# Conditioned transformer stack with local attention, S5 state-space layer and gated FFNs

A Trainium2 kernel in Tile, and a series of changes to it. Each change is traced through the code, then its result is given.

The kernel keeps the activations `h` transposed in SBUF and runs attentions, MLPs, an S5 layer and convolutional FFNs on them in turn. The tensor engine does most of the projections with operands split into a high and a low float32r part; the vector and scalar engines do norms, softmax and evacuations, and GpSimd the arithmetic of `s5_f_step` and the additions in `bias_load`. In each attention `run_chains` traces a chain's `pre` and score, its transposition `lag` passes later, and one `finish` per two chains; `pre` carries the next pair's projections and, in the first attention, the `s5_f_step` calls. Tags with a fixed number of slots order reuse: a tile takes its slot at its first write, and the slot passes on when all accesses to the earlier tile are done. The `actp` tags oh0 to oh7 and ol0 to ol7 are shared by the attention outputs `oT`, the MLP hidden tiles and the `spare` tiles of the S5 operators.

## The inputs

The reference program's inputs, by name, type and shape:

~~~text
x: float32 [1, 256, 1024]
c: float32 [1, 1024]
ctx: float32 [1, 256, 1024]
c_ctx: float32 [1024]
ada_w: float32 [2, 1024, 6144]
ada_b: float32 [2, 6144]
g_mix: float32 [2, 1024]
g_mlp: float32 [2, 1024]
mlp_w1: float32 [2, 1024, 4096]
mlp_w2: float32 [2, 4096, 1024]
na_wqkv: float32 [1, 1024, 3072]
na_q_gain: float32 [1, 64]
na_k_gain: float32 [1, 64]
na_rpb: float32 [1, 16, 15, 31]
na_wo: float32 [1, 1024, 1024]
swa_wqkv: float32 [1, 1024, 1536]
swa_q_gain: float32 [1, 64]
swa_k_gain: float32 [1, 64]
swa_sink: float32 [1, 16]
swa_wo: float32 [1, 1024, 1024]
a_norm_2: float32 [1, 1024]
a_w_in_2: float32 [1, 1024, 1024]
a_lam_re_2: float32 [1, 64, 64]
a_lam_im_2: float32 [1, 64, 64]
a_b_re_2: float32 [1, 64, 64, 16]
a_b_im_2: float32 [1, 64, 64, 16]
a_c_re_2: float32 [1, 64, 16, 64]
a_c_im_2: float32 [1, 64, 16, 64]
a_d_2: float32 [1, 1024]
a_log_dt_2: float32 [1, 64]
a_w_glu_2: float32 [1, 1024, 2048]
kv_norm_2: float32 [1024]
w_kv_2: float32 [1024, 2048]
k_norm_2: float32 [64]
b_norm_2: float32 [1, 1024]
b_w_q_2: float32 [1, 1024, 1024]
b_q_norm_2: float32 [1, 64]
b_w_o_2: float32 [1, 1024, 1024]
ffn_norm_2: float32 [2, 1024]
ffn_w_up_2: float32 [2, 1024, 5632]
ffn_conv_w_2: float32 [2, 3, 2816]
ffn_conv_b_2: float32 [2, 2816]
ffn_w_down_2: float32 [2, 2816, 1024]
~~~

## The kernel

This version passes the check below. Parts that the changes do not touch are left out, as marked.

~~~python
from contextlib import ExitStack
import numpy as np
import concourse.bass as bass
import concourse.tile as tile
from concourse import mybir
F32 = mybir.dt.float32
F32R = mybir.dt.float32r
AF = mybir.ActivationFunctionType
ALU = mybir.AluOpType
AX = mybir.AxisListType
PSUM = bass.MemoryType.PSUM
DRAM = bass.MemoryType.DRAM
D = 1024
KT = 8
NEG = -1e30
EPS = 1e-6
_CL = {}
def _layout():
    off = 0
    for name, n in (("id", 128), ("flip", 128), ("ones", 128), ("nam", 64), ("rc", 128),
                    ("rs", 128), ("sw0", 128), ("sw1", 128), ("hq", 2), ("dm", 16), ("eps", 1),
                    ("sel", 512)):
        _CL[name] = (off, off + n)
        off += n
    return off
_NC = _layout()
def constants():
    c = np.zeros((128, _NC), np.float32)
    def put(name, a):
        s, e = _CL[name]
        c[:, s:e] = a
# ... lines 32 to 64 left out
    return c
def build(tc, I, out, dbg=None):
    with ExitStack() as ctx:
        _build(ctx, tc, I, out, dbg)
def _build(ctx, tc, I, out, dbg):
    nc = tc.nc
    V, A, G, T = nc.vector, nc.scalar, nc.gpsimd, nc.tensor
    MUL, ADD, SUB = ALU.mult, ALU.add, ALU.subtract
# ... lines 73 to 75 left out
    const = ctx.enter_context(tc.tile_pool(name="const", bufs=1))
    rawp = ctx.enter_context(tc.tile_pool(name="rawp", bufs=4))
    dram = ctx.enter_context(tc.tile_pool(name="dram", bufs=1, space=DRAM))
    actp = ctx.enter_context(tc.tile_pool(name="actp", bufs=1))
    tmp = ctx.enter_context(tc.tile_pool(name="tmp", bufs=4))
    last = [None]
    def mark(name):
        if dbg is not None and "mark" in dbg:
            dbg["mark"].append((name, last[0].ins.name))
    def act(o, i, f, bias=None, scale=None, acc=None):
        kw = {}
        if bias is not None:
# ... lines 88 to 92 left out
        last[0] = A.activation(out=o, in_=i, func=f, **kw)
    def tt(o, a, b, op, e=None):
        (e or V).tensor_tensor(out=o, in0=a, in1=b, op=op)
    def stt(o, a, s, b, op0, op1):
        V.scalar_tensor_tensor(out=o, in0=a, scalar=s, in1=b, op0=op0, op1=op1)
    def ts(o, a, s1, op0, s2=None, op1=None, e=None):
        e = e or V
        if s2 is None:
            e.tensor_scalar(out=o, in0=a, scalar1=s1, scalar2=None, op0=op0)
        else:
            e.tensor_scalar(out=o, in0=a, scalar1=s1, scalar2=s2, op0=op0, op1=op1)
    def cp(o, i):
        V.tensor_copy(out=o, in_=i)
    def tmp_tile():
        return tmp.tile([128, 512], F32, tag="t", name="t")
    psum = {}
    def psum_pools(stack, **bufs):
        psum.clear()
        for tag, n in bufs.items():
            psum[tag] = stack.enter_context(tc.tile_pool(name=f"ps_{tag}", bufs=n, space=PSUM))
    def bank(tag):
        return psum[tag].tile([128, 512], F32, tag="b", name=tag)
    cst = const.tile([128, _NC], F32, name="cst")
    dma_a(out=cst, in_=I["cst"])
    def C(name):
        s, e = _CL[name]
        return cst[:, s:e]
    ident, flip, ones, eps = C("id"), C("flip"), C("ones"), C("eps")
    vt = const.tile([128, 384], F32, name="vt")
    swg = const.tile([128, 144], F32, name="swg")
    sl = const.tile([128, KT, 32], F32, name="sl")
    mods = [const.tile([128, 48, 2], F32, name=f"mods{l}") for l in range(2)]
    scg = [const.tile([128, 2, 8, 2], F32, name=f"scg{l}") for l in range(2)]
    adacc = const.tile([128, 256], F32, name="adacc")
    small = const.tile([128, 1], F32, name="small")
# ... lines 128 to 141 left out
        def rows(t, r0, src):
            dma_a(out=va[r0:r0 + src.shape[0], t, :], in_=src)
        def r128(ap):
            return ap.rearrange("(a b) -> a b", b=128)
        def r128l(ap):
            return ap.rearrange("l (a b) -> (l a) b", b=128)
# ... lines 148 to 160 left out
        def half(r, h, src):
            dma_a(out=va[r:r + 1, 2, 64 * h:64 * h + 64], in_=src)
# ... lines 163 to 184 left out
    def raw():
        return rawp.tile([128, 2048], F32, tag="raw", name="raw")
    def split(o_hi, o_lo, x):
        act(o_hi, x, AF.Copy)
        tt(o_lo, x, o_hi.bitcast(F32), SUB)
    wpool = [None]
    class Weights:
        def __init__(self, srcs, kt, n, by_k=False):
# ... lines 193 to 201 left out
            for k0, k1, c0, c1 in spans:
                m = (k1 - k0) * (c1 - c0)
                hi = wpool[0].tile([128, 1024], F32R, tag="whi", name="whi")[:, 0:m]
                lo = wpool[0].tile([128, 1024], F32R, tag="wlo", name="wlo")[:, 0:m]
# ... lines 206 to 209 left out
        def __call__(self, k, c0, c1):
            for k0, k1, a, b, hi, lo in self.parts:
                if k0 <= k < k1 and a <= c0 and c1 <= b:
                    return hi[:, k - k0, c0 - a:c1 - a], lo[:, k - k0, c0 - a:c1 - a]
            raise AssertionError("no such part")
    def wcols(w, c0, n, r0=0, nr=D):
        return w[r0:r0 + nr, c0:c0 + n].rearrange("(k p) n -> p k n", p=128)
    def mm_w(ps, w, c0, x, k, s0, s1, first, last_):
        a, b = w(k, c0, c0 + 128)
        xh, xl = x
        T.matmul(ps, lhsT=a, rhs=xh[k][:, s0:s1], start=first, stop=False)
        T.matmul(ps, lhsT=a, rhs=xl[k][:, s0:s1], start=False, stop=False)
        T.matmul(ps, lhsT=b, rhs=xh[k][:, s0:s1], start=False, stop=last_)
    def mm_x(ps, w, c0, c1, x, k, t0, first, last_):
        a, b = w(k, c0, c1)
        xh, xl = x
        T.matmul(ps, lhsT=xh[k][:, t0:t0 + 128], rhs=a, start=first, stop=False)
        T.matmul(ps, lhsT=xh[k][:, t0:t0 + 128], rhs=b, start=False, stop=False)
        T.matmul(ps, lhsT=xl[k][:, t0:t0 + 128], rhs=a, start=False, stop=last_)
# ... lines 229 to 238 left out
    def ada_steps(l, n):
        def step(ch):
            r = raw().rearrange("p (k n) -> p k n", k=2)
            dma(out=r, in_=wcols(I["ada_w"][l], n * 1024, 1024, ch * 256, 256))
            ps = bank("x")
            for k2 in range(2):
                for q in range(4):
                    T.matmul(ps[32 * q:32 * q + 32, 0:256], lhsT=sl[:, 2 * ch + k2, :],
                             rhs=r[:, k2, q * 256:(q + 1) * 256], start=k2 == 0, stop=k2 == 1)
            if ch == 0:
                cp(adacc, ps[:, 0:256])
            else:
                tt(adacc, adacc, ps[:, 0:256], ADD)
            if ch < 3:
                return
            pt = bank("x")
            for hf in range(2):
                T.transpose(pt[:, hf * 128:(hf + 1) * 128], adacc[:, hf * 128:(hf + 1) * 128], ident)
            m = mods[l][:, n * 8:(n + 1) * 8, :]
            for hf in range(2):
                pq = pt[:, hf * 128:(hf + 1) * 128].rearrange("p (q x) -> p q x", q=4)[:, :, 0:2]
                bq = adab[l][:, n * 8:(n + 1) * 8].rearrange("p (q h) -> p q h", h=2)[:, :, hf:hf + 1]
                tt(m.rearrange("p (q h) v -> p q h v", h=2)[:, :, hf, :], pq, bq.to_broadcast([128, 4, 2]), ADD)
            if n in (1, 4):
                g = (gmix if n == 1 else gmlp)[l]
                stt(scg[l][:, n // 4, :, :], m, 1.0, g.unsqueeze(2).to_broadcast([128, 8, 2]), ADD, MUL)
        return [lambda ch=ch: step(ch) for ch in range(4)]
    ada_q = []
    def ada_step():
        if ada_q:
            ada_q.pop(0)()
    def modcol(l, n, kt, v):
        return mods[l][:, n * 8 + kt, v:v + 1]
    h = [actp.tile([128, 256], F32, name=f"h{k}") for k in range(KT)]
    hc = [None] * KT
    def streams(n):
        return [h] if n == 256 else [h, hc]
    def rstd(n):
# ... lines 277 to 279 left out
        for k in range(KT):
            sq = tmp_tile()
            for v, hs in enumerate(streams(n)):
                act(sq[:, 256 * v:256 * v + 256], hs[k], AF.Square)
            for q in range(4):
                T.matmul(ps[32 * q:32 * q + 32, 0:w], lhsT=ones[:, 0:32], rhs=sq[:, q * w:(q + 1) * w],
                         start=k == 0, stop=k == KT - 1)
        sd = tmp.tile([128, 128], F32, tag="sd", name="sd", bufs=2)
# ... lines 288 to 292 left out
        return r
    def normed(x, r, n, gain, shift=None):
        xh, xl = x
        for k in range(KT):
            t = tmp_tile()
            for v, hs in enumerate(streams(n)):
                s = slice(256 * v, 256 * v + 256)
                stt(t[:, s], hs[k], gain(k, v), r[:, s], MUL, MUL)
                if shift is None:
                    split(xh[k][:, s], xl[k][:, s], t[:, s])
                else:
                    act(xh[k][:, s], t[:, s], AF.Identity, bias=shift(k, v))
                    stt(xl[k][:, s], t[:, s], shift(k, v), xh[k][:, s].bitcast(F32), ADD, SUB)
    def mod_norm(x, l, n0, n):
        normed(x, rstd(n), n, lambda k, v: scg[l][:, n0 // 3, k, v:v + 1], lambda k, v: modcol(l, n0, k, v))
    def new_x(pool, tag, n):
        return [[pool.tile([128, n], F32R, tag=f"{tag}{p}{k}", name=f"{tag}{p}{k}") for k in range(KT)]
                for p in "hl"]
    def gated_add(l, n, m, ps, ntok):
        for v, hs in enumerate(streams(ntok)):
            stt(hs[m], ps[:, 256 * v:256 * v + 256], modcol(l, n, m, v), hs[m], MUL, ADD)
    I32 = mybir.dt.int32
    def rsqrt(y, ss, n, pool):
        x = pool.tile([128, 16], F32, tag="rq", name="rq", bufs=2)[:, 0:n]
        t = pool.tile([128, 16], F32, tag="rt", name="rt", bufs=2)[:, 0:n]
# ... lines 318 to 324 left out
    def head_norm(views, pool):
        n = len(views)
        ss = pool.tile([128, 16], F32, tag="ss", name="ss")
        for i, ps in enumerate(views):
            sq = tmp_tile()
            act(sq[:, 0:256], ps, AF.Square)
            V.tensor_reduce(out=ss[:, i * 4:i * 4 + 4], in_=sq[:, 0:256].rearrange("p (h d) -> p h d", d=64),
                            axis=AX.X, op=ADD)
        ri = pool.tile([128, 16], F32, tag="ri", name="ri")
        rsqrt(ri[:, 0:4 * n], ss[:, 0:4 * n], 4 * n, pool)
        outs = []
        for i, ps in enumerate(views):
            q = pool.tile([128, 256], F32, tag="qn", name="qn", bufs=4)
            tt(q.rearrange("p (h d) -> p h d", d=64), ps.rearrange("p (h d) -> p h d", d=64),
               ri[:, i * 4:i * 4 + 4].unsqueeze(2).to_broadcast([128, 4, 64]), MUL)
            outs.append(q)
        return outs
    def dump(name, n):
        if dbg is not None and name in dbg:
            for v, hs in enumerate(streams(n)):
                for k in range(KT):
                    dma(out=dbg[name][k * 128:(k + 1) * 128, 256 * v:256 * v + 256], in_=hs[k])
    def cmul(o, a, b, t, conj=False, e=None):
        tt(t[0], a[0], b[0], MUL, e)
        tt(t[1], a[1], b[1], MUL, e)
# ... lines 350 to 356 left out
    edr = dram.tile([128, 64, 128], F32, name="edr")
    kdr = dram.tile([16, 64, 15, 16], F32, name="kdr")
    fdr = [dram.tile([128, 32, 2, 128], F32, name=f"fdr{i}") for i in range(2)]
    vdr = dram.tile([3, 128, 1024], F32, name="vdr")
    rpad = dram.tile([240, 128], F32, name="rpad")
    def spare(i, name):
        t = ("oh", "ol")[i // 8] + str(i % 8)
        return actp.tile([128, 512], F32, tag=t, name=name)
    s5f = {}
    def s5_load(pp):
        lt = pp.tile([32, 4, 128], F32, name="lt")
        ld = pp.tile([32, 2], F32, name="ld")
        dr = pp.tile([32, 32], F32, name="dr")
# ... lines 370 to 372 left out
        dma_a(out=dr, in_=I["a_d_2"][0].rearrange("(a b) -> a b", b=32))
        bt = [spare(i, f"bt{i}").rearrange("p (g h) -> p g h", h=16) for i in range(2)]
        for r, nm in ((0, "a_b_re_2"), (1, "a_b_im_2")):
            dma_a(out=bt[r], in_=I[nm][0].rearrange("(g j) p h -> (j p) g h", j=2))
        ci = []
        for i in range(8):
            c_ = spare((2, 3, 8, 9)[i % 4], f"ci{i}")[0:48].rearrange("p (g n) -> p g n", n=64)
            for r, nm in ((0, "a_c_re_2"), (1, "a_c_im_2")):
                dma_a(out=c_[32 * r:32 * r + 16], in_=I[nm][0, 8 * i:8 * i + 8].rearrange("g h p -> h g p"))
            ci.append(c_)
        return lt, ld, dr, bt, ci
    def s5_operators(pp, loads):
        lt, ld, dr, bt, ci = loads
        act(ld, ld, AF.Exp)
        for i in range(2):
# ... lines 388 to 392 left out
        L = pp.tile([128, 128], F32, name="L")
        cp(L, pl[:, 0:128])
        lre, lim, xre, th = [L[:, i * 32:(i + 1) * 32] for i in range(4)]
        sm = pp.tile([128, 16, 32], F32, name="sm")
        s_ = [sm[:, i, :] for i in range(16)]
        MAGIC = 12582912.0
# ... lines 399 to 413 left out
        pw = [pp.tile([128, 9, 32], F32, name=f"pw{i}") for i in range(2)]
# ... lines 415 to 418 left out
        tq = [pp.tile([128, 4, 32], F32, name=f"tq{i}") for i in range(2)]
# ... lines 420 to 425 left out
        vtab = [pp.tile([128, 32, 32], F32, tag=f"e{i}", name=f"e{i}") for i in range(2)]
# ... lines 427 to 429 left out
        for r in range(2):
            cp(vtab[r][:, :, 0].rearrange("p (j q) -> p j q", q=4), u[1][r].rearrange("p (q j) -> p j q", q=4))
        tb = [spare(10 + i, f"tb{i}").rearrange("p (g c) -> p g c", g=32) for i in range(2)]
        k = 1
        while k < 32:
# ... lines 435 to 440 left out
        rt = pp.tile([128, 32, 32], F32, tag="e0", name="e0")
# ... lines 442 to 455 left out
        bb = [pp.tile([128, 32, 16], F32, name=f"bb{i}") for i in range(2)]
        cb = [c_.unsqueeze(2).to_broadcast([128, 32, 16]) for c_ in (c0, c1)]
        tb = [tmp_tile().rearrange("p (g h) -> p g h", h=16) for _ in range(2)]
        cmul(bb, bt, cb, tb)
        ct = [spare(12 + i, f"ct{i}").rearrange("p (g h) -> p g h", h=16) for i in range(2)]
        pf = spare(14, "pf").rearrange("p (r t g) -> p r t g", r=2, t=8)
        for r in range(2):
            cp(pf[:, r], pw[r][:, 1:9, :])
# ... lines 464 to 470 left out
        cbk = [pp.tile([128, 4, 2, 2, 16], F32, name=f"cbk{i}") for i in range(2)]
        for r in range(2):
            G.memset(cbk[r], 0.0)
        dcl = pp.tile([128, 8], F32, name="dcl")
# ... lines 475 to 477 left out
        for q in range(4):
            cp(dcl[32 * q:32 * q + 32, :], pdk[32 * q:32 * q + 32, 8 * q:8 * q + 8])
        z = spare(15, "z")
        G.memset(z, 0.0)
        for r in range(2):
# ... lines 483 to 487 left out
        for i in range(2):
            kz = bass.AP(tensor=kdr.tensor, offset=kdr[0:1, 0:1, 0:1, 0:1].offset + 960 * i,
                         ap=[[1920, 128], [240, 4], [1, 112]])
            dma_g(out=kz, in_=z[:, 0:448].rearrange("p (g n) -> p g n", n=112))
        kst = [spare((10, 11)[i], f"kst{i}").rearrange("p (q j x) -> p q j x", q=2, j=8) for i in range(2)]
        for r in range(4):
            e = V if r < 3 else G
            em = [pp.tile([128, 4, 2, 8, 16], F32, tag=f"e{i}", name=f"e{i}") for i in range(2)]
            tm = [pp.tile([128, 2, 8, 16], F32, tag=f"tm{i}", name=f"tm{i}") for i in range(2)]
            pa = [x_[:, 0:8, :].rearrange("p t (q j) -> p q j t", q=4)[:, :, 2 * r:2 * r + 2, :] for x_ in pw]
            ma = [x_.rearrange("p (q j) h -> p q j h", q=4)[:, :, 2 * r:2 * r + 2, :] for x_ in bb]
            for q in range(4):
                cmul([x_[:, q] for x_ in em], [x_[:, q].unsqueeze(3).to_broadcast([128, 2, 8, 16]) for x_ in pa],
                     [x_[:, q].unsqueeze(2).to_broadcast([128, 2, 8, 16]) for x_ in ma], tm, e=e)
            for i in range(2):
                for j in range(2):
# ... lines 504 to 513 left out
            kt_ = pp.tile([128, 256], F32, tag="kt", name="kt")
# ... lines 515 to 523 left out
            for qh in range(2):
                et = pp.tile([128, 2, 4, 128], F32, tag="et", name="et", bufs=2)
# ... lines 526 to 536 left out
            for s in range(8):
                dma_g(out=kdr[:, 32 * qh:32 * qh + 32, 7 + s, :],
                      in_=kst[qh][16 * s:16 * s + 16].rearrange("p q j (i h) -> p (q j i) h", h=16))
    def s5_f_step(i):
        q, r = i // 4, i % 4
        g0 = 8 * q + 2 * r
        fm = spare(4 + i % 2, "fm").rearrange("p (r j t h) -> p r j t h", r=2, j=2, t=8)
        tm = spare(6 + i % 2, "ft").rearrange("p (r j t h) -> p r j t h", r=2, j=2, t=8)
        a = [s5f["pf"][:, x_, :, g0:g0 + 2].rearrange("p t j -> p j t").unsqueeze(3).to_broadcast([128, 2, 8, 16])
             for x_ in range(2)]
        m = [x_[:, g0:g0 + 2, :].unsqueeze(2).to_broadcast([128, 2, 8, 16]) for x_ in s5f["ct"]]
        t_ = [tm[:, 0], tm[:, 1]]
        tt(t_[0], a[0], m[0], MUL, G)
        tt(t_[1], a[1], m[1], MUL, G)
        tt(fm[:, 0], t_[0], t_[1], SUB, G)
        tt(t_[0], a[0], m[1], MUL, G)
        tt(t_[1], a[1], m[0], MUL, G)
        tt(t_[0], t_[0], t_[1], ADD, G)
        ts(fm[:, 1], t_[0], -1.0, MUL, 0.0, ADD, e=G)
        for x_ in range(2):
            for j in range(2):
                pj = slice(64 * j, 64 * j + 64)
                dma_g(out=fdr[x_][pj, g0:g0 + 2, j, :], in_=fm[pj, x_].rearrange("p j t h -> p j (t h)"))
    def softmax_rows(ps, n, at, idn, tail=None):
        st = at.tile([128, 4], F32, tag="st", name="st", bufs=4)
        V.tensor_reduce(out=st[:, 0:1], in_=ps, axis=AX.X, op=ALU.max, negate=True)
        if tail is not None:
            stt(st[:, 0:1], tail, -1.0, st[:, 0:1], MUL, ALU.min)
        p = at.tile([128, 512], F32, tag="p", name="p")
        act(p[:, 0:n], ps, AF.Exp, bias=st[:, 0:1], acc=st[:, 1:2])
        if tail is not None:
            act(st[:, 3:4], tail, AF.Exp, bias=st[:, 0:1])
            tt(st[:, 1:2], st[:, 1:2], st[:, 3:4], ADD)
        V.reciprocal(out=st[:, 2:3], in_=st[:, 1:2])
        dg = at.tile([128, 128], F32, tag="dg", name="dg")
# ... lines 572 to 574 left out
    def transposed(p, dg, nk, at):
        pt = bank("pt")
        for k in range(nk):
            T.matmul(pt[:, k * 128:(k + 1) * 128], lhsT=p[:, k * 128:(k + 1) * 128], rhs=dg)
        pT = at.tile([128, 512], F32, tag="pT", name="pT", bufs=4)
        flip_evac[0] ^= 1
        if flip_evac[0]:
            act(pT[:, 0:nk * 128], pt[:, 0:nk * 128], AF.Copy)
        else:
            cp(pT[:, 0:nk * 128], pt[:, 0:nk * 128])
        return pT
    def run_chains(chains, lag):
        st, pr = {}, {}
        n = len(chains)
        for i in range(n + lag + 1):
            j = i - lag
            if 0 <= j < n:
                pr[j] = chains[j][2](st.pop(j))
            if i < n:
                chains[i][0]()
                st[i] = chains[i][1]()
            j = i - lag - 1
            if 0 < j < n and j % 2 == 1:
                chains[j][3](pr.pop(j - 1), pr.pop(j))
    with ExitStack() as sa:
        xa = sa.enter_context(tc.tile_pool(name="xa", bufs=1))
        wpool[0] = sa.enter_context(tc.tile_pool(name="wspa", bufs=4))
        for k in range(KT):
            hc[k] = xa.tile([128, 256], F32, name=f"hc{k}")
        x = new_x(xa, "x", 512)
        with ExitStack() as s0:
            psum_pools(s0, x=8)
            vl = s0.enter_context(tc.tile_pool(name="vl", bufs=1))
            pp = s0.enter_context(tc.tile_pool(name="pp", bufs=1))
            va = vl.tile([128, 3, 128], F32, name="va")
            cc = vl.tile([16, 128], F32, name="cc")
            sc = vl.tile([16, 128], F32, name="sc")
            rp = vl.tile([120, 2, 128], F32, name="rp")
# ... lines 613 to 635 left out
                ada_step()
            r = rstd(512)
            s5_operators(pp, loads)
            normed(x, r, 512, lambda k, v: scg[0][:, 0, k, v:v + 1], lambda k, v: modcol(0, 0, k, v))
            mark("start")
        r0ap = rpad[0:1, 0:1]
        oT = [{}, {}]
        for n in (2, 3, 4, 5):
            ada_q += ada_steps(0, n)
        with ExitStack() as s0:
            psum_pools(s0, g=3, sc=2, pt=1, po=1, x=1)
            at = s0.enter_context(tc.tile_pool(name="at0", bufs=2))
            w = I["na_wqkv"][0]
            qk, vvs = {}, {}
            def qk_steps(pr, lead):
                c0 = pr * 128
                st = {}
                def load():
                    st["w"] = Weights([(0, wcols(w, c0, 128)), (128, wcols(w, D + c0, 128))], KT, 256, by_k=True)
                    st["qz"] = [at.tile([128, 512], F32, tag=f"qz{e}", name=f"qz{e}") for e in range(2)]
                    st["kT"] = at.tile([128, 512], F32, tag="kT", name="kT")
                    qk[pr] = (st["qz"], st["kT"])
                    st["b"] = [bank("g"), bank("g")] if lead else [None, None]
                def mm(b, t, ks):
                    if st["b"][b] is None:
                        st["b"][b] = bank("g")
                    for k in ks:
                        mm_x(st["b"][b][:, t * 256:(t + 1) * 256], st["w"], 0, 256, x, k, (2 * b + t) * 128,
                             k == 0, k == KT - 1)
                def mm_all():
                    for k in range(KT):
                        for b in range(2):
                            for t in range(2):
                                mm_x(st["b"][b][:, t * 256:(t + 1) * 256], st["w"], 0, 256, x, k, (2 * b + t) * 128,
                                     k == 0 and t == 0, k == KT - 1 and t == 1)
                def norm(b):
                    ps = st["b"][b]
                    st["qn", b] = head_norm([ps[:, 0:256], ps[:, 256:512]], at)
                def turn(b):
                    pt = bank("pt")
                    for t in range(2):
                        qn = st["qn", b][t]
                        T.matmul(pt[:, t * 128:(t + 1) * 128], lhsT=qn[:, 0:128], rhs=flip if b == 0 else ident)
                        T.matmul(pt[:, 256 + t * 128:384 + t * 128], lhsT=qn[:, 128:256], rhs=ident)
                    s = slice(256 * b, 256 * b + 256)
                    act(st["qz"][0][:, s], pt[:, 0:256], AF.Identity, scale=naq[0])
                    ts(st["qz"][1][:, s], pt[:, 0:256], naq[1], MUL)
                    act(st["kT"][:, s], pt[:, 256:512], AF.Identity, scale=nak)
                lo, hi_ = range(0, 4), range(4, 8)
                if lead:
                    return [load, mm_all, lambda: norm(0), lambda: norm(1), lambda: turn(0), lambda: turn(1)]
                return [load, ada_step,
                        lambda: mm(0, 0, lo), lambda: mm(0, 0, hi_), lambda: mm(0, 1, lo), lambda: mm(0, 1, hi_),
                        lambda: norm(0),
                        lambda: mm(1, 0, lo), lambda: mm(1, 0, hi_), lambda: turn(0),
                        lambda: mm(1, 1, lo), lambda: mm(1, 1, hi_), lambda: norm(1), lambda: turn(1)]
            def v_steps(g, b):
                st = {}
                def load():
                    if b == 0:
                        vvs[g, "w"] = Weights([(0, wcols(w, 2 * D + g * 256, 256))], KT, 256, by_k=True)
                        for i in range(2):
                            vvs[2 * g + i] = at.tile([128, 4, 128], F32, tag="vv", name="vv", bufs=4)
                    st["b"] = bank("g")
                def mm(t, ks):
                    for k in ks:
                        mm_x(st["b"][:, t * 256:(t + 1) * 256], vvs[g, "w"], 0, 256, x, k, (2 * b + t) * 128,
                             k == 0, k == KT - 1)
                def evac():
                    s = st["b"].rearrange("p (t j n) -> p t j n", t=2, j=2)
                    act(vvs[2 * g][:, 2 * b:2 * b + 2, :], s[:, :, 0, :], AF.Copy)
                    act(vvs[2 * g + 1][:, 2 * b:2 * b + 2, :], s[:, :, 1, :], AF.Copy)
                lo, hi_ = range(0, 4), range(4, 8)
                return [load, ada_step, lambda: mm(0, lo), lambda: mm(0, hi_), lambda: mm(1, lo), lambda: mm(1, hi_),
                        evac]
            bts = {}
            def bias_load(hd, qt):
                bt = at.tile([128, 4, 64], F32, tag="bt", name="bt", bufs=4)
                for r2 in range(2):
                    off = (hd * 15 - 2 * qt - r2 + 7) * 128
                    dma(out=bt[r2 * 64:(r2 + 1) * 64],
                        in_=bass.AP(tensor=r0ap.tensor, offset=r0ap.offset + off, ap=[[1, 64], [128, 4], [1, 64]]))
                tt(bt, bt, C("nam").unsqueeze(1).to_broadcast([128, 4, 64]), ADD, G)
                bts[hd, qt] = bt
            pos = {}
            def chain(pr, ctx_, qt, e, pre):
                hd = 2 * pr + e
                def score():
                    if not ctx_ and qt == 0 and e == 0:
                        pos[pr] = bank("po")
                    qz, kT = qk[pr]
                    s_ = bank("sc")
                    if ctx_:
# ... lines 729 to 733 left out
                def finish(p0, p1):
                    po = pos[pr]
                    o0 = 256 * ctx_ + 128 * qt
                    nk = 2 if ctx_ else 4
                    for k in range(nk):
                        for e_, pT in ((0, p0), (1, p1)):
                            T.matmul(po[64 * e_:64 * e_ + 64, o0:o0 + 128],
                                     lhsT=vvs[pr][:, (2 if ctx_ else 0) + k, 64 * e_:64 * e_ + 64],
                                     rhs=pT[:, k * 128:(k + 1) * 128], start=k == 0, stop=k == nk - 1)
                    if ctx_ and qt == 1:
                        for i, p_ in enumerate("hl"):
                            oT[i][pr] = actp.tile([128, 512], F32R, tag=f"o{p_}{pr}", name=f"o{p_}{pr}")
                        split(oT[0][pr], oT[1][pr], po)
                return (pre, score, lambda s_: transposed(*s_, 2 if ctx_ else 4, at), finish)
            for f in qk_steps(0, True) + v_steps(0, 0) + v_steps(0, 1):
                f()
            chains = []
            fstep = [0]
            def fill_f():
                if fstep[0] < 16:
                    s5_f_step(fstep[0])
                    fstep[0] += 1
            for pr in range(8):
                fill = []
                if pr < 7:
                    fill += qk_steps(pr + 1, False)
                if pr // 2 < 3:
                    fill += v_steps(pr // 2 + 1, pr % 2)
                n = 0
                for i in range(8):
                    cx, qt, e = i // 4, (i // 2) % 2, i % 2
                    m = -(-len(fill) * (i + 1) // 8)
                    part = fill[n:m]
                    n = m
                    def pre(part=part, i=i, pr=pr):
                        if i % 2 == 0 and pr < 4:
                            fill_f()
                        if i < 4 and pr == 0:
                            bias_load(i % 2, i // 2)
                        elif i >= 4 and pr < 7:
                            bias_load(2 * pr + 2 + i % 2, (i // 2) % 2)
                        for f in part:
                            f()
                    chains.append(chain(pr, cx, qt, e, pre))
            run_chains(chains, 2)
        mark("attn0")
        def w_tiles(src, ncols, ksteps=KT, r0=0, after=None):
            per = min(2048 // ksteps // 128, 2)
            st = {}
            out_ = []
            for m in range(ncols // 128):
                def get(m=m):
                    if m % per == 0:
                        st["w"] = Weights([(0, wcols(src, m * 128, 128 * per, r0, 128 * ksteps))], ksteps, 128 * per)
                        if after is not None:
                            after()
                    return st["w"], (m % per) * 128, m
                out_.append(get)
            return out_
        def products(tiles, x_, nk, n, evac, lead):
            def wrap(t):
                def f():
                    w_, c0, m = t()
                    return w_, c0, bank("g")[:, 0:n], m
                return f
            gemm_w([wrap(t) for t in tiles], x_, nk, 0, n, evac, lead)
        def mlp(l, ntok, x_, after=None):
            hid = new_x(actp, "o", 512)
            per = 512 // ntok
            nh = 8 * per
            hv = [[t[:, j * ntok:(j + 1) * ntok] for t in hx for j in range(per)] for hx in hid]
            for q in range(4 // per):
                def evac1(m, ps):
                    a = tmp_tile()[:, 0:ntok]
                    act(a, ps, AF.Relu)
                    tt(a, ps, a, MUL)
                    split(hv[0][m], hv[1][m], a)
# ... lines 811 to 814 left out
        with ExitStack() as s0:
            psum_pools(s0, g=5, x=3)
            products(w_tiles(I["na_wo"][0], D, after=ada_step), oT, KT, 512, lambda m, ps: gated_add(0, 2, m, ps, 512), 4)
            while ada_q:
                ada_step()
            mark("wo0")
            for n in range(6):
                ada_q += ada_steps(1, n)
            x = new_x(xa, "x", 512)
            mod_norm(x, 0, 3, 512)
            mark("norm0b")
# ... lines 826 to 829 left out
            dump("h0", 512)
            x = new_x(xa, "x", 512)
            mod_norm(x, 1, 0, 512)
            mark("norm1")
        oT = new_x(actp, "o", 512)
        with ExitStack() as s0:
            psum_pools(s0, g=2, sc=3, pt=2, po=1)
            at = s0.enter_context(tc.tile_pool(name="at1", bufs=3))
            w = I["swa_wqkv"][0]
            def rope(q, t, g, swap=False):
                q3 = q.rearrange("p (h d) -> p h d", d=64)
                tt(q3, q3, g.unsqueeze(1).to_broadcast([128, 4, 64]), MUL)
                if t is None:
                    return q
                cs = C("rc")[:, t * 64:(t + 1) * 64]
                sn = C("rs")[:, t * 64:(t + 1) * 64].rearrange("p (a f d) -> p a f d", a=2, f=2)
                o = at.tile([128, 256], F32, tag="qr", name="qr", bufs=2)
# ... lines 847 to 861 left out
            kT = [at.tile([128, 512], F32, tag=f"kT{i}", name=f"kT{i}", bufs=1) for i in range(2)]
            wt = Weights([(0, wcols(w, D, 256))], KT, 256, by_k=True)
            bs = [bank("g"), bank("g")]
            for k in range(KT):
                for t in range(4):
                    mm_x(bs[t // 2][:, (t % 2) * 256:(t % 2) * 256 + 256], wt, 0, 256, x, k, t * 128,
                         k == 0 and t % 2 == 0, k == KT - 1 and t % 2 == 1)
            for b in range(2):
                qn = head_norm([bs[b][:, 0:256], bs[b][:, 256:512]], at)
                pk = bank("pt")
                for t in range(2):
                    kr = rope(qn[t], t if b == 0 else None, gsw[1])
                    for i in range(2):
                        T.transpose(pk[:, i * 256 + t * 128:i * 256 + t * 128 + 128], kr[:, i * 128:(i + 1) * 128],
# ... lines 876 to 878 left out
            vv = at.tile([128, 4, 256], F32, tag="vv", name="vv", bufs=1)
            qzs = {}
            def v_steps1(wt, b):
                ps = bank("g")
                for t in range(2):
                    for k in range(KT):
                        mm_x(ps[:, t * 256:(t + 1) * 256], wt, 0, 256, x, k, (2 * b + t) * 128, k == 0, k == KT - 1)
                act(vv[:, 2 * b:2 * b + 2, :].rearrange("p t n -> p (t n)"), ps, AF.Copy)
            def q_steps(c):
# ... lines 888 to 890 left out
                def load():
                    st["w"] = Weights([(0, wcols(w, c0, 128)), (128, wcols(w, c0 + 256, 128))], KT, 256, by_k=True)
                    st["b"] = bank("g")
                def mm(t, ks):
                    for k in ks:
                        mm_x(st["b"][:, t * 256:(t + 1) * 256], st["w"], 0, 256, x, k, t * 128, k == 0, k == KT - 1)
                def norm():
                    st["q"] = head_norm([st["b"][:, 0:256], st["b"][:, 256:512]], at)
                def rot(t):
                    st["r", t] = rope(st["q"][t], t, gsw[0], True)
                def turn():
# ... lines 902 to 906 left out
                    qz = [at.tile([128, 512], F32, tag=f"qz{e}", name=f"qz{e}", bufs=2) for e in range(2)]
# ... lines 908 to 913 left out
            def chain(c, s, qt, j, pre):
# ... lines 915 to 917 left out
                def score():
                    if qt == 0 and j == 0:
                        pos[c, s] = bank("po")
                    s_ = bank("sc")
# ... lines 922 to 925 left out
                def finish(p0, p1):
# ... lines 927 to 932 left out
                    if qt == 1:
                        pr = 4 * b + 2 * s + i
                        split(oT[0][pr][:, 0:256], oT[1][pr][:, 0:256], po[:, 0:256])
                return (pre, score, lambda s_: transposed(*s_, 4, at), finish)
            for f in q_steps(0):
                f()
            wt = Weights([(0, wcols(w, D + 256, 256))], KT, 256, by_k=True)
            for b in range(2):
                v_steps1(wt, b)
            chains = []
            for c in range(4):
                fill = q_steps(c + 1) if c < 3 else []
                n = 0
                for i in range(8):
# ... lines 947 to 949 left out
                    def pre(part=part):
                        for f in part:
                            f()
                    chains.append(chain(c, i // 4, (i // 2) % 2, i % 2, pre))
            run_chains(chains, 3)
        mark("attn1")
    xb = ctx.enter_context(tc.tile_pool(name="xb", bufs=1))
    wpool[0] = ctx.enter_context(tc.tile_pool(name="wspb", bufs=5))
    with ExitStack() as s0:
        psum_pools(s0, g=5, x=3)
        products(w_tiles(I["swa_wo"][0], D), oT, KT, 256, lambda m, ps: gated_add(1, 2, m, ps, 256), 4)
        mark("wo1")
        x = new_x(xb, "x", 256)
        mod_norm(x, 1, 3, 256)
        mark("norm1b")
# ... lines 965 to 967 left out
    gT = [[actp.tile([128, 512], F32R, tag=f"o{p}{k}", name=f"g{p}{k}") for k in range(4)] for p in "hl"]
    gT = [[t[:, j * 256:(j + 1) * 256] for t in g_ for j in range(2)] for g_ in gT]
    with ExitStack() as s0:
        psum_pools(s0, g=4, x=4)
        sp = s0.enter_context(tc.tile_pool(name="s5", bufs=1))
        sp2 = s0.enter_context(tc.tile_pool(name="s5b", bufs=2))
        r = rstd(256)
        xn = [xb.tile([128, 256], F32, tag=f"xh{k}", name=f"xn{k}") for k in range(KT)]
# ... lines 976 to 979 left out
        for i in range(3):
            vtb.append([spare(4 + 8 * j + i, f"vt{i}{j}") for j in range(2)])
            for j in range(2):
                dma(out=vtb[i][j], in_=vdr[i, :, 512 * j:512 * j + 512])
        uT = sp.tile([128, 16, 128], F32, name="uT")
        sst = [sp.tile([128, 8, 4, 32], F32, name=f"sst{i}") for i in range(2)]
        for i in range(2):
            G.memset(sst[i][:, :, :, 0:1], 0.0)
        for hf in range(2):
# ... lines 989 to 994 left out
            us = sp2.tile([128, 8, 8, 16], F32, tag="us", name="us", bufs=1)
# ... lines 996 to 1012 left out
            for rr in range(2):
# ... lines 1014 to 1021 left out
                es = sp2.tile([128, 2, 4, 64], F32, tag="es", name="es")
# ... lines 1023 to 1033 left out
                xx = [sp2.tile([128, 256], F32, tag=f"xx{i}", name=f"xx{i}") for i in range(2)]
                tm = [sp2.tile([128, 256], F32, tag=f"xt{i}", name=f"xt{i}") for i in range(2)]
                cmul(xx, e4, vs, tm, conj=True)
                yy = [sp2.tile([128, 256], F32, tag=f"yy{i}", name=f"yy{i}") for i in range(2)]
                for i in range(2):
                    V.tensor_tensor_scan(out=yy[i], data0=vtb[2][r // 2][:, n0:n0 + 256], data1=xx[i], initial=0.0,
                                         op0=MUL, op1=ADD)
                def ch(x_):
                    return x_.rearrange("p (g c) -> p g c", c=32)[:, :, 0:31]
                cmul([x_[:, 2 * r:2 * r + 2].rearrange("p j q c -> p (j q) c")[:, :, 1:32] for x_ in sst],
                     [ch(x_) for x_ in yy], [ch(x_) for x_ in vs], [ch(x_) for x_ in tm])
        ys = sp.tile([128, 8, 16, 16], F32, name="ys")
        k0 = kdr[0:1, 0:1, 0:1, 0:1].offset
        for r in range(4):
# ... lines 1048 to 1062 left out
            for jp in range(2):
                for i in range(2):
                    for q in range(4):
                        T.matmul(ps[32 * q:32 * q + 32, jp * 256:(jp + 1) * 256], lhsT=sst[i][:, 2 * r + jp, q, :],
                                 rhs=fc[i][:, q, jp, :], start=False, stop=jp == 1 and i == 1)
            act(ys[:, :, 4 * r:4 * r + 4, :].rearrange("p t j h -> p j t h"),
                ps.rearrange("p (j t h) -> p j t h", j=4, t=8), AF.Gelu_apprx_tanh)
# ... lines 1070 to 1083 left out
    gpp = ctx.enter_context(tc.tile_pool(name="gpp", bufs=1))
    gp = [gpp.tile([128, 258], F32, name=f"gp{i}") for i in range(2)]
# ... lines 1086 to 1108 left out
    def add_h(m, ps):
        tt(h[m], ps, h[m], ADD)
    def conv_ffn(l, evac2):
        x_ = new_x(xb, "x", 256)
        normed(x_, rstd(256), 256, lambda k, v: ffnnorm[l][:, k:k + 1])
        mark(f"normf{l}")
        hid = new_x(actp, "o", 512)
        hv = [[t[:, j * 256:(j + 1) * 256] for t in hx for j in range(2)] for hx in hid]
        def evac(m, pv_, pg):
# ... lines 1118 to 1131 left out
        def glu(m, pv_, pg):
            sg = tmp_tile()
            act(sg[:, 0:256], pg, AF.Sigmoid)
            tt(sg[:, 0:256], sg[:, 0:256], pv_, MUL)
            tt(h[m], h[m], sg[:, 0:256], ADD)
# ... lines 1137 to 1142 left out
    with ExitStack() as s0:
        psum_pools(s0, g=3, z=2, pt=2, po=1)
        psum["x"] = psum["z"]
        at = s0.enter_context(tc.tile_pool(name="at2", bufs=2))
        ac = s0.enter_context(tc.tile_pool(name="at2c", bufs=1))
        r = rstd(256)
        xk = new_x(xb, "x", 256)
        xq = new_x(ac, "xq", 256)
        normed(xk, r, 256, lambda k, v: kvnorm[:, k:k + 1])
        normed(xq, r, 256, lambda k, v: bnorm[:, k:k + 1])
        mark("norm2")
        oT = new_x(actp, "o", 512)
        rst = ac.tile([128, 384], F32, name="rst")
        G.memset(rst, 0.0)
# ... lines 1157 to 1159 left out
        def g_steps(g):
            c0 = g * 256
            st = {}
            def load(nm, src):
                st[nm] = Weights([(0, src)], KT, 256, by_k=True)
                st[nm, "b"] = bank("g")
            def mm(nm, x_, t, ks):
                for k in ks:
                    mm_x(st[nm, "b"][:, t * 256:(t + 1) * 256], st[nm], 0, 256, x_, k, t * 128, k == 0, k == KT - 1)
            def norm(nm):
                b = st[nm, "b"]
                st[nm, "n"] = head_norm([b[:, 0:256], b[:, 256:512]], at)
            def turn(nm):
# ... lines 1173 to 1177 left out
                if nm == "k":
                    kT = at.tile([128, 512], F32, tag="kT", name="kT")
                    act(kT, pt, AF.Identity, scale=sbk)
                    grp[g, "k"] = kT
                else:
                    qz = [at.tile([128, 512], F32, tag=f"qz{e}", name=f"qz{e}") for e in range(2)]
# ... lines 1184 to 1186 left out
            def vout():
                vv = at.tile([128, 2, 256], F32, tag="vv", name="vv")
                act(vv.rearrange("p t n -> p (t n)"), st["v", "b"], AF.Copy)
                grp[g, "v"] = vv
# ... lines 1191 to 1207 left out
        def chain(g, i, e, pre):
            q0 = i * 256
            def score():
# ... lines 1211 to 1216 left out
                be = at.tile([128, 384], F32, tag="be", name="be", bufs=3)
                om = at.tile([128, 384], F32, tag="om", name="om")
# ... lines 1219 to 1226 left out
                cm = at.tile([128, 385], F32, tag="cm", name="cm")
# ... lines 1228 to 1232 left out
            def probs(be):
                pt = bank("pt")
                for k in range(3):
                    T.transpose(pt[:, k * 128:(k + 1) * 128], be[:, k * 128:(k + 1) * 128], ident)
                pT = at.tile([128, 384], F32, tag="pT", name="pT", bufs=4)
                cp(pT, pt[:, 0:384])
                return pT
            def finish(p0, p1):
                po, vv = pos[g, i], grp[g, "v"]
                for a, s0_, p_, st_, sp_ in ((0, 0, 0, True, False), (1, 128, 256, False, True)):
                    for e_, pT in ((0, p0), (1, p1)):
                        vc = i * 128 + e_ * 64
                        T.matmul(po[64 * e_:64 * e_ + 64, s0_:256], lhsT=vv[:, a, vc:vc + 64],
                                 rhs=pT[:, p_:p_ + 256 - s0_], start=st_, stop=sp_)
                pr = 2 * g + i
                split(oT[0][pr][:, 0:256], oT[1][pr][:, 0:256], po[:, 0:256])
# ... lines 1249 to 1259 left out
                def pre(part=part):
                    for f in part:
                        f()
# ... lines 1263 to 1265 left out
    with ExitStack() as s0:
        psum_pools(s0, g=5, x=3)
        otp = s0.enter_context(tc.tile_pool(name="otp", bufs=1))
# ... lines 1269 to 1271 left out
        ot = otp.tile([128, 2, 1024], F32, name="ot")
# ... lines 1273 to 1285 left out
_INS = ["x", "c", "ctx", "c_ctx", "ada_w", "ada_b", "g_mix", "g_mlp", "mlp_w1", "mlp_w2", "na_wqkv", "na_q_gain",
# ... lines 1287 to 1290 left out
def kernel(**inputs):
# ... lines 1292 to 1296 left out
    I = {n: nc.dram_tensor(n, a.shape, mybir.dt.from_np(a.dtype), kind="ExternalInput").ap() for n, a in arrays.items()}
    o = nc.dram_tensor("out", (1, 256, D), F32, kind="ExternalOutput").ap()
# ... lines 1299 to 1303 left out
~~~

## The check

Each version is built for the chip and then run in the instruction-level simulator with its race detector on. The run must end, and the outputs must be finite and agree with the reference within bounds. A version can fail by a data race (a PSUM bank conflict among them), a semaphore race, a deadlock, NaN or inf, wrong values, a read of memory that it has not written, or a refusal by the build. The simulator fills memory that was never written with NaN and refuses most reads of bytes that still belong to an earlier tile. Tile gives a tile its slot at its first write; tiles of one tag take their slots in the order in which the code first writes them, while other ready work may be reordered; a deadlock over slots is found when the kernel is built.

## Change 1, to the kernel above

~~~diff
--- before.py
+++ after.py
@@ -710,7 +710,7 @@
                         evac]
             bts = {}
             def bias_load(hd, qt):
-                bt = at.tile([128, 4, 64], F32, tag="bt", name="bt", bufs=4)
+                bt = at.tile([128, 4, 64], F32, tag="bt", name="bt", bufs=3)
                 for r2 in range(2):
                     off = (hd * 15 - 2 * qt - r2 + 7) * 128
                     dma(out=bt[r2 * 64:(r2 + 1) * 64],
~~~

The change cuts the buffers of tag "bt" in bias_load from four to three. Two things are to be checked: whether the fourth bt tile of a pair can get a slot without holding up the scores that release an earlier one, and whether each bts[hd, qt] keeps its slot until the score that reads it has run.

Tag "bt" has three slots in pool `at`. For pair 0, `bias_load(i % 2, i // 2)` stands in the `pre` of chain i, and the score of chain i follows it. For later pairs the four loads stand in chains 4 to 7 of pair `pr`, and their scores are chains 0 to 3 of pair `pr + 1`. The fourth load therefore waits for the next pair's chain 0, traced one pass later. That score needs the first bt tile, `qk[pr + 1]` and tiles of other tags. Besides its own two DMAs, only the addition on GpSimd into it and the score of chain 3 need the fourth tile. Other ready work may be placed ahead of the waiting DMA, so no circle forms.

The keys are 16 heads times 2 values of `qt`, 32 in all, and 4 + 7 x 4 = 32 loads are made, in the order of the scores. A tile's release depends on all its accessors: two DMAs, the addition and the score's read. A slot passes on only after that read, so each score finds its own bias.

Verdict: it passes the check.

Result: the version passed the check.

## Change 2, on top of change 1

~~~diff
--- before.py
+++ after.py
@@ -540,8 +540,8 @@
     def s5_f_step(i):
         q, r = i // 4, i % 4
         g0 = 8 * q + 2 * r
-        fm = spare(4 + i % 2, "fm").rearrange("p (r j t h) -> p r j t h", r=2, j=2, t=8)
-        tm = spare(6 + i % 2, "ft").rearrange("p (r j t h) -> p r j t h", r=2, j=2, t=8)
+        fm = spare(8 + i % 2, "fm").rearrange("p (r j t h) -> p r j t h", r=2, j=2, t=8)
+        tm = spare(10 + i % 2, "ft").rearrange("p (r j t h) -> p r j t h", r=2, j=2, t=8)
         a = [s5f["pf"][:, x_, :, g0:g0 + 2].rearrange("p t j -> p j t").unsqueeze(3).to_broadcast([128, 2, 8, 16])
              for x_ in range(2)]
         m = [x_[:, g0:g0 + 2, :].unsqueeze(2).to_broadcast([128, 2, 8, 16]) for x_ in s5f["ct"]]
@@ -586,13 +586,17 @@
     def run_chains(chains, lag):
         st, pr = {}, {}
         n = len(chains)
-        for i in range(n + lag + 1):
+        for i in range(n + lag + 3):
+            if i < n:
+                if chains[i][0] is not None:
+                    chains[i][0]()
+                st[i] = chains[i][1]()
             j = i - lag
             if 0 <= j < n:
                 pr[j] = chains[j][2](st.pop(j))
-            if i < n:
-                chains[i][0]()
-                st[i] = chains[i][1]()
+            j = i - lag - 2
+            if j >= 0 and j % 2 == 0 and j + 1 < n + 1:
+                pass
             j = i - lag - 1
             if 0 < j < n and j % 2 == 1:
                 chains[j][3](pr.pop(j - 1), pr.pop(j))
@@ -639,7 +643,7 @@
             normed(x, r, 512, lambda k, v: scg[0][:, 0, k, v:v + 1], lambda k, v: modcol(0, 0, k, v))
             mark("start")
         r0ap = rpad[0:1, 0:1]
-        oT = [{}, {}]
+        oT = new_x(actp, "o", 512)
         for n in (2, 3, 4, 5):
             ada_q += ada_steps(0, n)
         with ExitStack() as s0:
@@ -667,7 +671,7 @@
                         for b in range(2):
                             for t in range(2):
                                 mm_x(st["b"][b][:, t * 256:(t + 1) * 256], st["w"], 0, 256, x, k, (2 * b + t) * 128,
-                                     k == 0 and t == 0, k == KT - 1 and t == 1)
+                                     k == 0 and t == 0, k == KT - 1)
                 def norm(b):
                     ps = st["b"][b]
                     st["qn", b] = head_norm([ps[:, 0:256], ps[:, 256:512]], at)
@@ -741,8 +745,6 @@
                                      lhsT=vvs[pr][:, (2 if ctx_ else 0) + k, 64 * e_:64 * e_ + 64],
                                      rhs=pT[:, k * 128:(k + 1) * 128], start=k == 0, stop=k == nk - 1)
                     if ctx_ and qt == 1:
-                        for i, p_ in enumerate("hl"):
-                            oT[i][pr] = actp.tile([128, 512], F32R, tag=f"o{p_}{pr}", name=f"o{p_}{pr}")
                         split(oT[0][pr], oT[1][pr], po)
                 return (pre, score, lambda s_: transposed(*s_, 2 if ctx_ else 4, at), finish)
             for f in qk_steps(0, True) + v_steps(0, 0) + v_steps(0, 1):
@@ -766,7 +768,7 @@
                     part = fill[n:m]
                     n = m
                     def pre(part=part, i=i, pr=pr):
-                        if i % 2 == 0 and pr < 4:
+                        if i in (0, 4):
                             fill_f()
                         if i < 4 and pr == 0:
                             bias_load(i % 2, i // 2)
@@ -865,7 +867,7 @@
             for k in range(KT):
                 for t in range(4):
                     mm_x(bs[t // 2][:, (t % 2) * 256:(t % 2) * 256 + 256], wt, 0, 256, x, k, t * 128,
-                         k == 0 and t % 2 == 0, k == KT - 1 and t % 2 == 1)
+                         k == 0 and t % 2 == 0, k == KT - 1)
             for b in range(2):
                 qn = head_norm([bs[b][:, 0:256], bs[b][:, 256:512]], at)
                 pk = bank("pt")
~~~

The change moves fm and ft to spare(8)–spare(11), creates oT up front, spaces fill_f over all pairs, puts each score before transposed, and sets the stop flag at the end of each half t in two projections. Two things are to be checked: whether every p and dg slot is released for the score that reuses it, and whether every s5_f_step can get its slots alongside the oT[1] tiles that finish writes.

Pool `at0` has bufs=2, so score i takes the p and dg slots of chain i - 2, and that chain's `transposed` now stands after score i in the same pass. It reads tiles written two passes earlier and needs nothing of score i, so these slots come free.

`fill_f` now puts step 2·pr at pass 8·pr. Even steps write fm on ol0 and ft on ol2. `finish` of pair 0 is traced in pass 10 and its `split` writes oT[1][0] on ol0. Step 4, in pass 16, writes ft on ol2; its fm then waits for oT[1][0], which is read by the `na_wo` products. Step 6, pass 24, waits for ol2 behind step 4's ft. Pair 2's `split`, pass 26, needs ol2 for oT[1][2] after step 6, and the products need oT[1][2]. The circle is closed, and pair 2 keeps the only "po" bank.

`k == KT - 1` alone also stops the bank after half t = 0, before t = 1's last start=False matmuls. On a chip `last_mm` has no effect, as the Trainium skill's PSUM page states; the deadlock stops the build, so no matmul is run.

Verdict: it deadlocks.

Result: the version deadlocked.

~~~text
DeadlockException: Deadlock detected!
Tile ft_2868 (needed by I-2869, InstTensorTensor from kernel.py::95) is waiting for a slot of tag 'ol2' of pool 'actp' (bufs=1); all of that tag's slots are held by ft_2403.
Tile ft_3102 (needed by I-3103, InstTensorTensor from kernel.py::95) is waiting for a slot of tag 'ol3' of pool 'actp' (bufs=1); all of that tag's slots are held by ft_2637.
Tile fm_2402 (needed by I-2406, InstTensorTensor from kernel.py::95) is waiting for a slot of tag 'ol0' of pool 'actp' (bufs=1); all of that tag's slots are held by ol0_1149.
Tile fm_2636 (needed by I-2640, InstTensorTensor from kernel.py::95) is waiting for a slot of tag 'ol1' of pool 'actp' (bufs=1); all of that tag's slots are held by ol1_1150.
[cut]
~~~

## Change 3, to the kernel above

~~~diff
--- before.py
+++ after.py
@@ -586,13 +586,17 @@
     def run_chains(chains, lag):
         st, pr = {}, {}
         n = len(chains)
-        for i in range(n + lag + 1):
+        for i in range(n + lag + 3):
+            if i < n:
+                if chains[i][0] is not None:
+                    chains[i][0]()
+                st[i] = chains[i][1]()
             j = i - lag
             if 0 <= j < n:
                 pr[j] = chains[j][2](st.pop(j))
-            if i < n:
-                chains[i][0]()
-                st[i] = chains[i][1]()
+            j = i - lag - 2
+            if j >= 0 and j % 2 == 0 and j + 1 < n + 1:
+                pass
             j = i - lag - 1
             if 0 < j < n and j % 2 == 1:
                 chains[j][3](pr.pop(j - 1), pr.pop(j))
~~~

The change makes run_chains trace each chain's pre and score before the transposed of the chain lag places earlier, and adds two loop passes. Two things are to be checked: whether a p or dg slot needed by a score can be released by a transposed traced after it, and whether finish still receives both pT tiles of every pair exactly once.

Pool `at0` has bufs=2 with lag 2, `at1` bufs=3 with lag 3, so score i takes the p and dg slots of chain i - lag. `chains[j][2](st.pop(j))` for that chain now stands after it in the same pass. It reads p and dg written lag passes earlier and needs a "pt" bank and a pT slot. In the first attention a `turn` in a `pre` of pair `pr` may hold the one "pt" bank before it; that `turn` needs qz and kT slots freed by scores of pair `pr - 1`, whose own slots are released in earlier passes. pT of chain j follows that of j - 4, whose `finish` is traced two or three passes before. In the last attention `probs` reads `be`, which has three slots, and likewise needs a "pt" bank and a pT slot. Nothing here waits for score i, and ready work may be reordered, so the slots come free.

`st[i]` is set in pass i and popped in pass i + lag, where `pr[j]` is set once. With n = 64 and lag 2, chain 63 is finished in pass 66. Passes 67 and 68 give j = 65 and 66, then 64 and 65, which `0 <= j < n` and `0 < j < n` reject. The added `j = i - lag - 2` leads only to `pass`. Each pair's two pT tiles are popped once.

Verdict: it passes the check.

Result: the version passed the check.

## Change 4, to the kernel above

~~~diff
--- before.py
+++ after.py
@@ -540,8 +540,8 @@
     def s5_f_step(i):
         q, r = i // 4, i % 4
         g0 = 8 * q + 2 * r
-        fm = spare(4 + i % 2, "fm").rearrange("p (r j t h) -> p r j t h", r=2, j=2, t=8)
-        tm = spare(6 + i % 2, "ft").rearrange("p (r j t h) -> p r j t h", r=2, j=2, t=8)
+        fm = spare(8 + i % 2, "fm").rearrange("p (r j t h) -> p r j t h", r=2, j=2, t=8)
+        tm = spare(10 + i % 2, "ft").rearrange("p (r j t h) -> p r j t h", r=2, j=2, t=8)
         a = [s5f["pf"][:, x_, :, g0:g0 + 2].rearrange("p t j -> p j t").unsqueeze(3).to_broadcast([128, 2, 8, 16])
              for x_ in range(2)]
         m = [x_[:, g0:g0 + 2, :].unsqueeze(2).to_broadcast([128, 2, 8, 16]) for x_ in s5f["ct"]]
~~~

The change moves the fm and ft tiles of s5_f_step from spare(4)–spare(7) to spare(8)–spare(11), tags ol0 to ol3. Two things are to be checked: whether the ci, tb and kst tiles that used these tags are released before fm and ft are written, and whether each fm and ft can get its slot given when finish first writes oT[1][0] to oT[1][3].

`s5_operators` takes ci from `loads`, makes tb and kst, and is traced whole before the first chain. `s5_f_step` takes from it only `s5f["pf"]` on ol6 and `s5f["ct"]` on ol4 and ol5. The earlier tiles on ol0 to ol3 hold nothing back.

Step k stands in the `pre` of chain 2k. Even steps put fm on ol0 and ft on ol2. `finish` of pair 0 handles chain 7 in pass 10, and its `split` first writes oT[1][0] on ol0. Step 6 comes in pass 12: it writes ft on ol2, then `tt(fm[:, 0], t_[0], t_[1], SUB, G)` waits for ol0. oT[1][0] is released only after the `na_wo` products, which need all eight oT[1] tiles.

Step 6 keeps ft, since it uses `t_[0]` again later. The ft tiles of steps 8, 10 and 12 (passes 16, 20, 24) queue for the single ol2 slot. Pair 2's `split`, pass 26, queues behind them for oT[1][2]. So step 6 waits for the products, the products for oT[1][2], and oT[1][2] for step 6. Pair 2's undrained "po" bank, the only one, also stops pair 3.

Verdict: it deadlocks.

Result: the version deadlocked.

~~~text
DeadlockException: Deadlock detected!
Tile ft_2446 (needed by I-2447, InstTensorTensor from kernel.py::95) is waiting for a slot of tag 'ol2' of pool 'actp' (bufs=1); all of that tag's slots are held by ft_2221.
Tile ft_3064 (needed by I-3065, InstTensorTensor from kernel.py::95) is waiting for a slot of tag 'ol3' of pool 'actp' (bufs=1); all of that tag's slots are held by ft_2832.
Tile fm_2220 (needed by I-2224, InstTensorTensor from kernel.py::95) is waiting for a slot of tag 'ol0' of pool 'actp' (bufs=1); all of that tag's slots are held by ol0_2161.
Tile fm_2831 (needed by I-2835, InstTensorTensor from kernel.py::95) is waiting for a slot of tag 'ol1' of pool 'actp' (bufs=1); all of that tag's slots are held by ol1_2637.
[cut]
~~~

## Change 5, to the kernel above

~~~diff
--- before.py
+++ after.py
@@ -540,8 +540,8 @@
     def s5_f_step(i):
         q, r = i // 4, i % 4
         g0 = 8 * q + 2 * r
-        fm = spare(4 + i % 2, "fm").rearrange("p (r j t h) -> p r j t h", r=2, j=2, t=8)
-        tm = spare(6 + i % 2, "ft").rearrange("p (r j t h) -> p r j t h", r=2, j=2, t=8)
+        fm = spare(8 + i % 2, "fm").rearrange("p (r j t h) -> p r j t h", r=2, j=2, t=8)
+        tm = spare(10 + i % 2, "ft").rearrange("p (r j t h) -> p r j t h", r=2, j=2, t=8)
         a = [s5f["pf"][:, x_, :, g0:g0 + 2].rearrange("p t j -> p j t").unsqueeze(3).to_broadcast([128, 2, 8, 16])
              for x_ in range(2)]
         m = [x_[:, g0:g0 + 2, :].unsqueeze(2).to_broadcast([128, 2, 8, 16]) for x_ in s5f["ct"]]
@@ -639,7 +639,7 @@
             normed(x, r, 512, lambda k, v: scg[0][:, 0, k, v:v + 1], lambda k, v: modcol(0, 0, k, v))
             mark("start")
         r0ap = rpad[0:1, 0:1]
-        oT = [{}, {}]
+        oT = new_x(actp, "o", 512)
         for n in (2, 3, 4, 5):
             ada_q += ada_steps(0, n)
         with ExitStack() as s0:
~~~

The change moves fm and ft in s5_f_step to spare(8)–spare(11) and also creates oT tiles with new_x before the first attention, while finish still makes its own. Two things are to be checked: whether every fm and ft can get its ol0–ol3 slot given when split first writes oT[1], and whether the oT tiles created early leave their tags' slots to bt, ct and pf until those are read.

The even calls of `s5_f_step` write ft on ol2 and then fm on ol0, one slot each. Step k is traced in the `pre` of chain 2k. `split` for pair 0 stands in the `finish` of pass 10 and writes oT[1][0] on ol0. Step 6 follows in pass 12: its ft takes ol2, and its fm waits for ol0. That slot comes back after the `na_wo` products, which read every oT[1] tile.

Step 8, pass 16, needs ol2, still held by step 6's ft, which later lines of step 6 read. Steps 10 and 12 queue behind it. In pass 26 pair 2's `split` wants ol2 for oT[1][2], behind these in the tag's order. The products wait for oT[1][2], oT[1][2] for step 6's ft, and step 6 for the products. Pair 2 cannot drain `po`, and "po" has one bank, so pair 3 stops too.

The early `new_x` tiles are never written: `finish` still sets `oT[i][pr] = actp.tile(...)` before each `split`. A tile takes its slot at its first write, so these take nothing from bt, ct or pf, and nothing in them breaks the circle.

Verdict: it deadlocks.

Result: the version deadlocked.

~~~text
DeadlockException: Deadlock detected!
Tile ft_2462 (needed by I-2463, InstTensorTensor from kernel.py::95) is waiting for a slot of tag 'ol2' of pool 'actp' (bufs=1); all of that tag's slots are held by ft_2237.
Tile ft_3080 (needed by I-3081, InstTensorTensor from kernel.py::95) is waiting for a slot of tag 'ol3' of pool 'actp' (bufs=1); all of that tag's slots are held by ft_2848.
Tile fm_2236 (needed by I-2240, InstTensorTensor from kernel.py::95) is waiting for a slot of tag 'ol0' of pool 'actp' (bufs=1); all of that tag's slots are held by ol0_2177.
Tile fm_2847 (needed by I-2851, InstTensorTensor from kernel.py::95) is waiting for a slot of tag 'ol1' of pool 'actp' (bufs=1); all of that tag's slots are held by ol1_2653.
[cut]
~~~
